# A change to a kernel

A Trainium2 kernel in raw Bass. Each change is traced through the code before it is run; then its result is given, and at the end why.

## The inputs

From the reference program:

~~~python
D_MODEL = 1024
BATCH = 1
SEQ = 256
DEPTH = 1
DEC_BATCH = 8
DEC_SEQ = 8
PAST_LEN = 2048
PAGE_SIZE = 128
LRU_WIDTH = D_MODEL
LRU_HEADS = 16
LRU_BLOCK = LRU_WIDTH // LRU_HEADS
LRU_C = 8.0
CONV_A_WIDTH = 4
SC_WIDTH = D_MODEL
CONV_B_WIDTH = 3
IN_WIDTH = 2 * LRU_WIDTH + 3 * SC_WIDTH + 2 * D_MODEL
N_EXPERTS = 32
TOP_K = 4
D_FF = D_MODEL
SWIGLU_LIMIT = 7.0
SWIGLU_ALPHA = 1.702
MOE_BLOCK = 128
LN_EPS = 1e-5
DEEPNORM_ALPHA = (2.0 * DEPTH) ** 0.25
DEEPNORM_BETA = (8.0 * DEPTH) ** -0.25
kernel_name = "hawk_shortconv_moe_deepnorm_step"
_drawn_inputs = setup_inputs
def setup_inputs(seed: int = 0) -> dict:
    key = jax.random.key(seed)
    ks = jax.random.split(key, 26)
    nrm = lambda k, shape, scale: scale * jax.random.normal(k, shape, jnp.float32)
    u = jax.random.uniform(ks[9], (DEPTH, LRU_WIDTH), jnp.float32, 0.9, 0.999)
    a0 = u ** (1.0 / LRU_C)
    lru_lambda = jnp.log(a0) - jnp.log1p(-a0)
    return {
        "x_prompt": nrm(ks[0], (BATCH, SEQ, D_MODEL), 1.0),
        "x_sample": nrm(ks[1], (DEC_BATCH, DEC_SEQ, D_MODEL), 1.0),
        "state_rglru_h": nrm(ks[2], (DEPTH, DEC_BATCH, LRU_WIDTH), 0.5),
        "state_rglru_conv": nrm(ks[3], (DEPTH, DEC_BATCH, CONV_A_WIDTH - 1, LRU_WIDTH), 1.0),
        "state_shortconv": nrm(ks[4], (DEPTH, DEC_BATCH, CONV_B_WIDTH - 1, SC_WIDTH), 1.0),
        "w_in": nrm(ks[5], (DEPTH, D_MODEL, IN_WIDTH), D_MODEL ** -0.5),
        "b_in": nrm(ks[6], (DEPTH, IN_WIDTH), 0.02),
        "conv_a_w": nrm(ks[7], (DEPTH, CONV_A_WIDTH, LRU_WIDTH), CONV_A_WIDTH ** -0.5),
        "conv_a_b": nrm(ks[8], (DEPTH, LRU_WIDTH), 0.02),
        "lru_wa": nrm(ks[10], (DEPTH, LRU_HEADS, LRU_BLOCK, LRU_BLOCK), LRU_BLOCK ** -0.5),
        "lru_ba": nrm(ks[11], (DEPTH, LRU_WIDTH), 0.02),
        "lru_wx": nrm(ks[12], (DEPTH, LRU_HEADS, LRU_BLOCK, LRU_BLOCK), LRU_BLOCK ** -0.5),
        "lru_bx": nrm(ks[13], (DEPTH, LRU_WIDTH), 0.02),
        "lru_lambda": lru_lambda,
        "conv_b_w": nrm(ks[14], (DEPTH, CONV_B_WIDTH, SC_WIDTH), CONV_B_WIDTH ** -0.5),
        "w_out": nrm(ks[15], (DEPTH, D_MODEL, D_MODEL), DEEPNORM_BETA * D_MODEL ** -0.5),
        "ln1_g": 1.0 + nrm(ks[16], (DEPTH, D_MODEL), 0.02),
        "ln1_b": nrm(ks[17], (DEPTH, D_MODEL), 0.02),
        "router_w": nrm(ks[18], (DEPTH, D_MODEL, N_EXPERTS), D_MODEL ** -0.5),
        "router_b": nrm(ks[19], (DEPTH, N_EXPERTS), 0.01),
        "w_gu": nrm(ks[20], (DEPTH, N_EXPERTS, D_MODEL, 2 * D_FF), D_MODEL ** -0.5),
        "b_gu": nrm(ks[21], (DEPTH, N_EXPERTS, 2 * D_FF), 0.02),
        "w_down": nrm(ks[22], (DEPTH, N_EXPERTS, D_FF, D_MODEL), DEEPNORM_BETA * D_FF ** -0.5),
        "b_down": nrm(ks[23], (DEPTH, N_EXPERTS, D_MODEL), 0.02),
        "ln2_g": 1.0 + nrm(ks[24], (DEPTH, D_MODEL), 0.02),
        "ln2_b": nrm(ks[25], (DEPTH, D_MODEL), 0.02),
    }
def setup_inputs(seed=0):
    import zlib
    import numpy as np
    out = dict(_drawn_inputs(seed))
    spreads = {}
    factors = {'lru_ba': 8.0,
     'lru_bx': 7.129,
     'router_b': 3.084,
     'b_gu': 8.0,
     'b_down': 6.379,
     'ln2_g': 2.85,
     'ln2_b': 2.807}
    for name, (base, spread) in spreads.items():
        noise = np.random.default_rng([zlib.crc32(name.encode()), seed]).standard_normal(out[name].shape)
        drawn = base * np.exp(spread * noise) if base else spread * noise
        out[name] = __import__('jax').numpy.asarray(drawn.astype(out[name].dtype))
    for name, factor in factors.items():
        out[name] = (out[name] * factor).astype(out[name].dtype)
    return out
~~~

## The kernel

This version passes the check below. Parts that the changes do not touch are left out, as marked.

~~~python
from contextlib import ExitStack
import concourse.bass as bass
from concourse import mybir
P = 128
D = 1024
KC = D // P
SEQ, DB, DS = 256, 8, 8
NS = DB * DS
T = SEQ + NS
TILES = [(0, P), (P, P), (2 * P, NS)]
IN_W = 7 * D
NP = 7 * KC
# ... lines 13 to 16 left out
NE, TOPK, FF = 32, 4, 1024
ROWS = 64
MAX_EXTRA = T * TOPK // ROWS
NB = (T + ROWS - 1) // ROWS
HALF = 512
# ... lines 22 to 26 left out
CAW, CAB, LBA, LBX, LAM, CBW, BIN = 0, 32, 40, 48, 56, 64, 88
# ... lines 28 to 32 left out
F32R = mybir.dt.float32r
I32 = mybir.dt.int32
# ... lines 35 to 42 stand in the diff
K_DENSE, K_PAIR = 20, 4
class Chain:
    def __init__(self, eng, sem):
        self.eng, self.sem, self.n, self.off = eng, sem, 0, 0
# ... lines 47 to 50 left out
def hybrid_layer(nc, x_prompt, x_sample, state_h, state_conv, state_sc, w_in, b_in, conv_a_w,
                 conv_a_b, lru_wa, lru_ba, lru_wx, lru_bx, lru_lambda, conv_b_w, w_out, ln1_g,
                 ln1_b, router_w, router_b, w_gu, b_gu, w_down, b_down, ln2_g, ln2_b,
# ... lines 54 to 56 left out
    with ctx:
        def sb(name, shape, dt=F32):
            return ctx.enter_context(nc.sbuf_tensor(name, shape, dt))
        def sem(name):
            return ctx.enter_context(nc.semaphore(name))
# ... lines 62 to 65 left out
        GU, DN = 0, 10 * slot
        XT, X1 = DN + 8 * slot, DN + 8 * slot + 12 * D
        MID = X1 + 12 * D
        MID_SIZE = 4 * 3776
        at = [MID + MID_SIZE + 2 * slot]
        def place(name, shape, offset, dt=F32):
            return nc.alloc_sbuf_tensor_at(name, shape, dt, offset=base + offset)
        def small_tile(name, shape, dt=F32):
            n = 4
            for d in shape[1:]:
                n *= d
            at[0] += -(-n // 32) * 32
            assert at[0] <= size, at[0] - size
            return place(name, shape, at[0] - -(-n // 32) * 32, dt)
        ring_gu = place("ring_gu", [P, 10, 2 * FF], GU)
        ring_dn = place("ring_dn", [P, 8, 2 * D], DN)
# ... lines 82 to 107 left out
        x_tok = place("x_tok", [P, 3, D], XT)
        x1 = place("x1", [P, 3, D], X1)
        y_acc = x_tok
        wab = x1[:, 0:2, :].rearrange("p a (c n) -> p a c n", c=KC)
        st_rows = x1[:, 2, :]
        x_hi = place("x_hi", [P, KC, T], MID, F32R)
        x_lo = place("x_lo", [P, KC, T], MID + 10 * D, F32R)
# ... lines 115 to 132 stand in the diff
        mv = small_tile("mv", [P, 3, 8])
        small = small_tile("small", [P, 8])
        row_no = small_tile("row_no", [P, 1])
        PS = ctx.enter_context(nc.psum_tensor("PS", [P, 8, HALF], F32))
        tiles = place("tiles", [P, 12 * T + 2 * P], GU + 8 * slot)
        bgt, cgt, vt, gel, tma, tmb, xc, tr, ti, rr, aa, sq = (tiles[:, i * T:(i + 1) * T] for i in range(12))
        wcur = tiles[:, 12 * T:12 * T + 2 * P].rearrange("p (a n) -> p a n", a=2)
# ... lines 140 to 143 left out
        def halves(ap):
            return ap.rearrange("p (a n) -> p a n", a=2)
        def pr(t):
            return t[:, 0:SEQ]
# ... lines 148 to 161 stand in the diff
            assert rat[0] <= D
            return x_tok[:, 2, rat[0] - n:rat[0]]
# ... lines 164 to 175 left out
        oh4 = mid[:, 2240:2624].rearrange("p (t k e) -> p t k e", t=3, k=TOPK)
        og4 = mid[:, 2624:3008].rearrange("p (t k e) -> p t k e", t=3, k=TOPK)
        x_in = sem("x_in")
        prm_in, st_in, wab_in, misc_in, ln_in = (sem(n) for n in
                                                 ("prm_in", "st_in", "wab_in", "misc_in", "ln_in"))
# ... lines 181 to 187 stand in the diff
        const_ok, zero_ok, pool_own = sem("const_ok"), sem("zero_ok"), sem("pool_own")
        x_turned, prm_turned, st_turned = sem("x_turned"), sem("prm_turned"), sem("st_turned")
# ... lines 190 to 197 left out
        so_turned, so_ok = sem("so_turned"), sem("so_ok")
        var_ok, std_ok, x1_ok = sem("var_ok"), sem("std_ok"), sem("x1_ok")
# ... lines 200 to 215 stand in the diff
        block = ctx.enter_context(nc.Block())
        win_v = w_in[0].rearrange("(k p) n -> p k n", p=P)
        wout_v = w_out[0].rearrange("(k p) n -> p k n", p=P)
        slot_out = ring_dn[:, 0:4, :].rearrange("p j (k n) -> p j k n", k=2)
        ln_g, ln_b = ring_dn[:, 6, 0:D], ring_dn[:, 6, D:2 * D]
        ln2g, ln2b = ring_gu[:, OWN, 0:D], ring_gu[:, OWN, D:2 * D]
        @block.sync
        def _(sp):
            def load_piece(q):
                if q >= RING:
                    sp.wait_ge(lo_ok, q - RING + 1)
                col = ORDER[q % 7] * D + (q // 7) * P
# ... lines 228 to 232 left out
            rows = 0
            for src, n in ((conv_a_w, 32), (conv_a_b, 8), (lru_ba, 8), (lru_bx, 8), (lru_lambda, 8), (conv_b_w, 24)):
                v = src[0] if n > 8 else src
                sp.dma_start(vrows[rows:rows + n, 0, :], v.rearrange("a (c p) -> (a c) p", p=P)).then_inc(prm_in, 16)
# ... lines 237 to 254 left out
            sp.dma_start(rb[:, :], router_b[0:1, :].to_broadcast([P, NE])).then_inc(misc_in, 16)
            sp.dma_start(ln_g, ln1_g[0:1, :].to_broadcast([P, D])).then_inc(ln_in, 16)
            sp.dma_start(ln_b, ln1_b[0:1, :].to_broadcast([P, D])).then_inc(ln_in, 16)
            for j in range(4):
                if j < 2:
                    sp.wait_ge(lo_ok, NP - 2 + 2 * j)
# ... lines 261 to 266 stand in the diff
                    sp.wait_ge(gu_used, used)
                sp.dma_start(gu_tile(s, k), src).then_inc(gu_in[gu_slot(s, k)], 16)
            def load_dn(e, s, u):
                sp.dma_start(ring_dn[:, 4 * s + u, :].rearrange("p (k n) -> p k n", k=2),
                             w_down[0, ds(e, 1), 2 * u * P:(2 * u + 2) * P, :]
# ... lines 272 to 274 left out
            sp.wait_ge(block_ok, KC + 1)
# ... lines 276 to 283 stand in the diff
            sp.wait_ge(x1_ok, 3)
# ... lines 285 to 289 left out
            def load_pair(before, experts, early=False):
                for s in range(2):
                    for k in range(KC) if early and s == 0 else (0, *gu_order[:-OWN], *range(1, OWN)):
                        load_gu(experts[s], s, k, before * 16 + (16 + gu_count(0, k) if s == 1 and k >= OWN else
                                                                 gu_count(1 if k >= OWN else s, k)))
                    for u in range(4):
                        sp.wait_ge(dn_used, before * 8 + (4 * s + u + 1))
                        load_dn(experts[s], s, u)
            load_pair(0, [2, 3], early=True)
            with sp.Fori(1, NE // 2 - 1) as before:
                load_pair(before, [2 * before + 2, 2 * before + 3])
            sp.wait_ge(items_ok, 1)
            n_pairs = sp.value_load(pairs[0:1, 0:1], min_val=NE // 2, max_val=(NE + MAX_EXTRA) // 2)
            with sp.If(n_pairs > NE // 2):
                with sp.Fori(NE // 2 - 1, n_pairs - 1) as before:
                    ea = sp.value_load(items[0:1, 0, ds(2 * before + 2, 1)], min_val=0, max_val=NE - 1)
                    eb = sp.value_load(items[0:1, 0, ds(2 * before + 3, 1)], min_val=0, max_val=NE - 1)
                    load_pair(before, [ea, eb])
            sp.wait_ge(gu_used, n_pairs * 16)
            sp.dma_start(ln2g, ln2_g[0:1, :].to_broadcast([P, D])).then_inc(ln2_in, 16)
            sp.dma_start(ln2b, ln2_b[0:1, :].to_broadcast([P, D])).then_inc(ln2_in, 16)
            for q, (t, _) in enumerate(LAST_SUMS):
                t0, n = TILES[t]
# ... lines 313 to 316 left out
                dst = y_prompt[0, t0:t0 + n, :] if t < 2 else y_sample.rearrange("b s d -> (b s) d")
                sp.dma_start(dst, x1[0:n, t, :]).then_inc(out_sem, 16)
            sp.wait_ge(out_sem, 48)
        @block.gpsimd
        def _(pool):
            pool.memset(ident[:, :], 0.0).then_inc(pool_own, 1)
            pool.memset(upper[:, :], 1.0).then_inc(pool_own, 1)
            pool.memset(ones[:, :], 1.0).then_inc(const_ok, 1)
# ... lines 325 to 334 left out
            with pool.Fori(0, KC // PB) as g:
                for q in range(7 * PB):
                    pool.wait_ge(hi_ok, g * (7 * PB) + (q + 1))
                    pool.tensor_tensor(w_lo[:, q % RING], raw[:, q % RING], w_hi[:, q % RING].bitcast(F32),
                                       ALU.subtract).then_inc(lo_ok, 1)
            for q, (t, _) in enumerate(LAST_SUMS[:2]):
                n = TILES[t][1]
                pool.wait_ge(scaled_ok, q + 1)
                pool.tensor_tensor(x1[0:n, t, :], x1[0:n, t, :], ln2g[0:n, :], ALU.mult).then_inc(pool_own, 1)
                pool.wait_ge(pool_own, q + 3)
                pool.tensor_tensor(x1[0:n, t, :], x1[0:n, t, :], ln2b[0:n, :], ALU.add).then_inc(out_ok, 1)
        @block.scalar
        def _(act):
            def split_high(q):
# ... lines 349 to 351 left out
                act.activation(w_hi[:, q % RING], raw[:, q % RING], ACT.Copy).then_inc(hi_ok, 1)
            split_high(0)
            for k in range(KC):
                act.wait_ge(x_turned, k + 1)
                act.activation(x_hi[:, k, :], PS[:, k % 6, 0:T], ACT.Copy).then_inc(proj_taken, 1)
            split_high(1)
            act.wait_ge(prm_turned, 1)
            act.activation(prm, PS[:, 6, 0:NPRM], ACT.Copy).then_inc(gates_taken, 1)
# ... lines 360 to 364 left out
            act.activation(spt[:, 0, :], spt[:, 1, :], ACT.Exp, scale=-1.0).then_inc(prm_ok, 1)
            act.wait_ge(prm_ok, 3)
            for q in range(NP):
                c, j = q // 7, q % 7
                m = ORDER[j]
                bias = prm[:, BIN + m * KC + c:BIN + m * KC + c + 1]
# ... lines 371 to 374 left out
                if m == XA:
                    act.wait_ge(xa_free, c + 1)
                    act.activation(xa_p[:, 3:259], pr(ps), ACT.Identity, bias=bias)
                    act.activation(xa_s[:, :, 3:11], sm(ps), ACT.Identity, bias=bias).then_inc(proj_taken, 1)
                elif m in (CG, V, BG):
                    if m == CG:
                        act.wait_ge(block_ok, c + 1)
                    act.activation({CG: cgt, V: vt, BG: bgt}[m], ps, ACT.Identity, bias=bias).then_inc(proj_taken, 1)
                elif m == GA:
                    act.activation(gel, ps, ACT.Gelu_apprx_tanh, bias=bias).then_inc(proj_taken, 1)
                else:
                    dst, o = (tma, c) if m == MA else (tmb, KC + c)
                    act.activation(dst, ps, ACT.Tanh, bias=bhalf[:, o:o + 1], scale=0.5).then_inc(proj_taken, 1)
                if j == 6:
# ... lines 389 to 391 left out
                    act.activation(tr, PS[:, 6, 0:T], ACT.Tanh, bias=ghalf[:, c:c + 1], scale=0.5)\
                       .then_inc(gates_taken, 1)
                    act.wait_ge(gates_taken, 2 * c + 4)
                    act.activation(tr, tr, ACT.Tanh, bias=sp2[:, c:c + 1], scale=sp2[:, c:c + 1]).then_inc(t_ok, 1)
                    act.wait_ge(t_ok, c + 1)
                    act.activation(sq, tr, ACT.Sqrt).then_inc(sq_ok, 1)
            def turned(q):
                t0, n = TILES[T_ORDER[q]]
# ... lines 400 to 402 left out
                    src = PS[:, b:b + 2, :].rearrange("p a (k m) -> p (a k) m", m=P)
# ... lines 404 to 411 stand in the diff
                act.activation(mv[0:n, t, 3:4], mv[0:n, t, 2:3], ACT.Sqrt).then_inc(std_ok, 1)
# ... lines 413 to 416 left out
            act.activation(so_rows.rearrange("r (a n) -> r a n", a=2), PS[0:54, 6:8, :], ACT.Copy)\
# ... lines 418 to 421 left out
            for dst, n in ((h_prompt[0], 1), (h_sample[0], 8), (conv_prompt[0, 0], 3),
                           (conv_sample[0].rearrange("b j d -> (b j) d"), 24), (sc_prompt[0, 0], 2),
                           (sc_sample[0].rearrange("b j d -> (b j) d"), 16)):
                act.dma_start(dst, so_rows[row:row + n, :]).then_inc(so_out, 16)
# ... lines 426 to 433 stand in the diff
            def take_xgT(count):
                act.wait_ge(tx_done, count)
                act.activation(xgT_f, PS[:, TB, :], ACT.Copy).then_inc(xgT_ok, 1)
            take_xg(1)
            take_xgT(1)
            act.wait_ge(items_ok, 1)
            n_pairs = act.value_load(pairs[0:1, 0:1], min_val=NE // 2, max_val=(NE + MAX_EXTRA) // 2)
            with act.Fori(0, n_pairs) as p:
                for s in range(2):
# ... lines 443 to 462 stand in the diff
        @block.tensor
        def _(pe):
            mm = pe.matmul
            def keep_busy(n, bank):
                for _ in range(n):
                    mm(PS[:, bank, 0:P], ones[:, :], ones[:, :], start=True, stop=True)
# ... lines 469 to 481 left out
            pe.transpose(PS[:, 6, BIN:NPRM], vrows[0:7 * KC, 1, :], ident[0:7 * KC, 0:7 * KC]).then_inc(prm_turned, 1)
# ... lines 483 to 487 left out
            with pe.Fori(0, KC // PB) as g:
                for q in range(7 * PB):
# ... lines 490 to 499 left out
                    if j == 6:
# ... lines 501 to 503 left out
                        for a in range(2):
                            mm(PS[:, 6 + a, 0:T], wcur[:, a, :], xc, start=True, stop=True).then_inc(gates_done, 1)
            pe.wait_ge(proj_taken, KC + 7 * KC)
            def project(t, a, ks):
                t0, n = TILES[t]
# ... lines 509 to 534 left out
            def logits(q):
                t = T_ORDER[q]
                t0, n = TILES[t]
# ... lines 538 to 557 left out
            for t in range(4):
                terms = [(ones, u) for u in range(min(t, 3))] + ([(upper, t)] if t < 3 else [])
                for q, (m, u) in enumerate(terms):
# ... lines 561 to 571 stand in the diff
                    for a in range(2):
                        last = mm(PS[64 * a:64 * a + 64, XB, :], onehot[0:n, t, :],
                                  x1[0:n, t, a * HALF:(a + 1) * HALF], start=(t == 0), stop=(t == 2))
                last.then_inc(xg_done, 1)
            def turn(src, done):
# ... lines 577 to 593 stand in the diff
            for a in range(2):
                last = mm(PS[0:1, 5, 128 + a * NE:128 + (a + 1) * NE], tabc[:, a:a + 1], ident[:, 0:NE],
                          start=True, stop=True)
            last.then_inc(tab_done, 1)
            keep_busy(2, 1)
# ... lines 599 to 612 stand in the diff
                            for a in range(2):
                                last = mm(PS[64 * a:64 * a + 64, b, :], xgT[:, k % 4, k // 4, :],
# ... lines 615 to 640 stand in the diff
                            pe.wait_ge(dn_in[u], p * 16 + 16)
# ... lines 642 to 672 stand in the diff
            dve.memset(xa_p[:, 0:3], 0.0).then_inc(xa_free, 1)
            link(dve.memset(cv_p[:, 0:2], 0.0))
            for k in range(KC):
                dve.wait_ge(proj_taken, k + 1)
                dve.tensor_tensor(x_lo[:, k, :], PS[:, k % 6, 0:T], x_hi[:, k, :].bitcast(F32), ALU.subtract)\
# ... lines 678 to 698 left out
            dve.memset(small[:, :], 0.0).then_inc(block_ok, 1)
            def par(col, c):
                return prm[:, ds(c + col, 1)]
            def stt(out, in0, scalar, in1, op0, op1):
                return dve.scalar_tensor_tensor(out=out, in0=in0, scalar=scalar, in1=in1, op0=op0, op1=op1)
            dve.wait_ge(wab_in, 64)
            with dve.Fori(0, KC) as c:
# ... lines 706 to 753 left out
                link(dve.tensor_tensor(small[:, :], sm(aa)[:, :, 0], state(0, 8), ALU.mult))
                dve.memset(sm(aa)[:, :, 0], 0.0)
                link(dve.tensor_tensor(sm(ti)[:, :, 0], sm(ti)[:, :, 0], small[:, :], ALU.add))
# ... lines 757 to 760 left out
                dve.tensor_tensor(mixT[:, ds(c, 1), :].rearrange("p a t -> p (a t)"), tma, tmb, ALU.add)\
                   .then_inc(block_ok, 1)
                assert link.n - start == K_DENSE, link.n - start
# ... lines 764 to 769 stand in the diff
                link(dve.bn_aggr(mv[0:n, t, 0:2], stat[0:n, t, :, :]))
                dve.tensor_scalar(mv[0:n, t, 2:3], mv[0:n, t, 1:2], (4 if count < 3 else 1) * EPS, None, ALU.add)\
                   .then_inc(var_ok, 1)
                dve.wait_ge(var_ok, count + 1)
                if b is not None:
                    stt(halves(x1[0:n, t, :]), src, mv[0:n, t, 0:1], halves(g[0:n, :]), ALU.subtract, ALU.mult)
                dve.wait_ge(std_ok, count + 1)
                v, r, w = (mv[0:n, t, k:k + 1] for k in (2, 4, 5))
                link(dve.reciprocal(r, mv[0:n, t, 3:4]))
                link(stt(w, r, v, r, ALU.mult, ALU.mult))
# ... lines 780 to 785 left out
            for q, t in enumerate(T_ORDER):
                n = TILES[t][1]
                for h in range(2):
                    dve.wait_ge(wout_done, 1 if t == 2 else 2 * t + 2 + h)
                    cols = slice(h * HALF, (h + 1) * HALF)
                    if t == 2 and h == 1:
                        dve.wait_ge(shifted, 1)
                        mixed = x1[0:n, t, cols]
                    else:
                        mixed = PS[0:n, 2 * t + h, :]
                    link(stt(x1[0:n, t, cols], x_tok[0:n, t, cols], 2 * ALPHA, mixed, ALU.mult, ALU.add))
                    statistics(t, n, halves(x1[0:n, t, :]), h)
                normalise(t, n, halves(x1[0:n, t, :]), q, ln_g, ln_b).then_inc(x1_ok, 1)
# ... lines 799 to 806 stand in the diff
            dve.tensor_tensor(lg[:, 0:2, :], PS[:, 4, 0:2 * NE].rearrange("p (t e) -> p t e", t=2),
                              rb[:, :].unsqueeze(1).to_broadcast([P, 2, NE]), ALU.add)
            link(dve.tensor_copy(small[:, 0:1], ones[:, 0:1]))
# ... lines 810 to 829 left out
            link(dve.tensor_tensor(ek, ek, es.unsqueeze(2).to_broadcast([P, 3, TOPK]), ALU.mult))
            for t in range(3):
                last = dve.tensor_tensor(og4[:, t], oh4[:, t],
                                         ek[:, t, :].unsqueeze(2).to_broadcast([P, TOPK, NE]), ALU.mult)
            link(last)
# ... lines 835 to 841 stand in the diff
            link(dve.tensor_scalar(posm[:, :, :], posm[:, :, :], -1.0, None, ALU.add))
# ... lines 843 to 856 stand in the diff
            link(dve.tensor_tensor_scan(incl, ones[:, 0:NE], ext, 0.0, ALU.mult, ALU.add))
            link(dve.tensor_tensor(excl, incl, ext, ALU.subtract))
            link(dve.tensor_scalar(low, excl, row_no[:, 0:1], None, ALU.is_le))
            link(stt(hit, incl, row_no[:, 0:1], low, ALU.is_gt, ALU.mult))
            dve.tensor_tensor(tab[:, 0, :], hit, iota[:, 0:NE], ALU.mult)
            link(stt(low, excl, row_no[:, 0:1], hit, ALU.subtract, ALU.mult))
            link(stt(tab[:, 1, :], hit, float(NB - 1), low, ALU.mult, ALU.add))
            dve.tensor_reduce(tabc, tab, AX_X, ALU.add).then_inc(tab_ok, 1)
            link(dve.tensor_scalar(prf[0:1, 0:10], iota[0:1, 0:20:2], incl[0:1, NE - 1:NE], None, ALU.is_lt))
# ... lines 866 to 928 stand in the diff
                    normalise(t, n, y, q + 3, None, None).then_inc(spread_ok, 1)
                else:
                    normalise(t, n, y, q + 3, ln2g, ln2b).then_inc(last_ok, 1)
_INS = ["x_prompt", "x_sample", "state_rglru_h", "state_rglru_conv", "state_shortconv", "w_in", "b_in", "conv_a_w",
        "conv_a_b", "lru_wa", "lru_ba", "lru_wx", "lru_bx", "lru_lambda", "conv_b_w", "w_out", "ln1_g", "ln1_b",
        "router_w", "router_b", "w_gu", "b_gu", "w_down", "b_down", "ln2_g", "ln2_b"]
_OUTS = [(1, SEQ, D), (DB, DS, D), (1, 1, D), (1, 1, 3, D), (1, 1, 2, D), (1, DB, D), (1, DB, 3, D), (1, DB, 2, D)]
# ... lines 936 to 951 left out
~~~

## The check

Each version is built for the chip and then run in the instruction-level simulator with its race detector on. The run must end, and the outputs must be finite and agree with the reference within bounds. A version can fail by a data race, a semaphore race, a deadlock, NaN or inf, wrong values, a read of memory that it has not written, or a refusal by the build. The simulator fills memory that was never written with NaN and refuses most reads of bytes that still belong to an earlier tile.

## Change 1, to the kernel above

~~~diff
--- before.py
+++ after.py
@@ -35,8 +35,6 @@
 U32 = mybir.dt.uint32
 ds = bass.ds
 XB, TB, CB = 2, 3, (4, 6, 4)
-BIAS_SUMS = ((1, 6), (0, 4), (2, 2))
-BIAS_AT = NE // 4
 LAST_SUMS = ((1, 6), (0, 4), (2, 0))
 T_ORDER = (2, 0, 1)
 XT_BANK = {2: 5, 0: 0, 1: 2}
@@ -115,18 +113,21 @@
         mixT = place("mixT", [P, KC, T], MID + 20 * D)
         xT = place("xT", [P, KC, T], MID)
         so_rows = x_tok[0:54, 0, :]
-        brow = place("brow", [2 * NE, 2 * FF], MID + MID_SIZE)
-        bgu, bdn, gT = brow[0:NE, :], brow[NE:2 * NE, 0:D], brow[NE:2 * NE, D:D + T]
+        bias4 = place("bias4", [P, 3, HALF], MID + 28 * HALF, F32R)
+        onehot = place("onehot", [P, 3, ROWS], MID + 20 * D)
+        posT4 = place("posT4", [P, T], MID + 20 * D + 12 * ROWS, F32R)
         ident = small_tile("ident", [P, P])
         upper = small_tile("upper", [P, P])
         ones = small_tile("ones", [P, P])
         iota = small_tile("iota", [P, (NB + 1) * ROWS])
         rw = small_tile("rw", [P, KC, NE])
+        esel4 = place("esel4", [P, 2, 2, ROWS], at[0] - 4 * KC * NE, F32R)
         rb = small_tile("rb", [P, NE])
         posm = small_tile("posm", [P, 3, NE])
         gate = small_tile("gate", [P, 3, NE])
-        gateh = small_tile("gateh", [P, 3, NE])
-        gt_sb = small_tile("gt_sb", [P, 2, T])
+        onehotT = small_tile("onehotT", [P, 2, T], F32R)
+        where4 = small_tile("where4", [P, 2, NE])
+        row_at = small_tile("row_at", [P, NB + 1])
         items = small_tile("items", [1, 2, 64], I32)
         pairs = small_tile("pairs", [1, 4], I32)
         stat = small_tile("stat", [P, 3, 2, 6])
@@ -148,14 +149,15 @@
         def sm(t):
             return t[:, SEQ:T].rearrange("p (b s) -> p b s", b=DB)
         mid = place("mid", [P, MID_SIZE // 4], MID)
-        xg_sb, xgT_f, y_sb = (mid[:, i * HALF:(i + 1) * HALF] for i in range(3))
+        xg_sb, xgT_f = (mid[:, i * HALF:(i + 1) * HALF] for i in range(2))
+        y_hi = place("y_hi", [P, HALF], MID + 8 * HALF, F32R)
+        y_lo = place("y_lo", [P, HALF], MID + 12 * HALF, F32R)
         hT_f = xg_sb
         xgT = xgT_f.rearrange("p (j a r) -> p j a r", j=4, a=2)
         hT = hT_f.rearrange("p (j a r) -> p j a r", j=4, a=2)
-        onehot = mid[:, 1536:1728].rearrange("p (t r) -> p t r", t=3)
-        cgate = mid[:, 1728:2112].rearrange("p (t a r) -> p t a r", t=3, a=2)
-        esel = mid[0:NE, 2112:2240].rearrange("p (s r) -> p s r", s=2)
-        gm, th, up = (mid[:, 2240 + i * HALF:2240 + (i + 1) * HALF] for i in range(3))
+        gm, th, up = (mid[:, i * HALF:(i + 1) * HALF] for i in range(4, 7))
+        bias_raw = mid[:, 4 * HALF:7 * HALF]
+        pos4 = mid[:, 2240:2240 + 3 * P].rearrange("p (t a h e) -> p t a h e", t=3, a=2, h=2)
         rat = [0]
         def route(n):
             rat[0] += n
@@ -181,7 +183,7 @@
         raw_in = [sem(f"raw_in{j}") for j in range(RING)]
         hi_ok, lo_ok = sem("hi_ok"), sem("lo_ok")
         wout_in = [sem(f"wout_in{j}") for j in range(4)]
-        bias_in = sem("bias_in")
+        bias_in, bias_hi, bias_ok = sem("bias_in"), sem("bias_hi"), sem("bias_ok")
         ln2_in = sem("ln2_in")
         gu_in = [sem(f"gu_in{k}") for k in range(KC + OWN)]
         dn_in = [sem(f"dn_in{k}") for k in range(8)]
@@ -200,16 +202,15 @@
         x1_turned, x1T_ok, lg_done, lg_taken = (sem(n) for n in ("x1_turned", "x1T_ok", "lg_done", "lg_taken"))
         top_ok, exp_ok = sem("top_ok"), sem("exp_ok")
         mask_ok, rank_done, gate_ok = sem("mask_ok"), sem("rank_done"), sem("gate_ok")
-        g_turned, gT_ok = sem("g_turned"), sem("gT_ok")
+        pos_ok, pos_turned, posT_ok = sem("pos_ok"), sem("pos_turned"), sem("posT_ok")
         tab_ok, tab_done, items_ok = sem("tab_ok"), sem("tab_done"), sem("items_ok")
-        oh_ok, cg_ok = sem("oh_ok"), sem("cg_ok")
+        oh_ok = sem("oh_ok")
         xg_done, xg_ok, tx_done, xgT_ok = (sem(n) for n in ("xg_done", "xg_ok", "tx_done", "xgT_ok"))
-        gt_done, gt_ok = sem("gt_done"), sem("gt_ok")
+        spread_done, ohT_ok = sem("spread_done"), sem("ohT_ok")
         gu_used, dn_used = sem("gu_used"), sem("dn_used")
-        gm_ok, th_ok, h_ok, ht_done, hT_ok, y_ok = (
-            sem(n) for n in ("gm_ok", "th_ok", "h_ok", "ht_done", "hT_ok", "y_ok"))
+        gm_ok, th_ok, h_ok, ht_done, hT_ok, yhi_ok, ylo_ok = (
+            sem(n) for n in ("gm_ok", "th_ok", "h_ok", "ht_done", "hT_ok", "yhi_ok", "ylo_ok"))
         c_done, c_taken = sem("c_done"), sem("c_taken")
-        bias_done, bias_taken = sem("bias_done"), sem("bias_taken")
         spread_ok, scaled_ok = sem("spread_ok"), sem("scaled_ok")
         out_ok, last_ok, out_sem, so_out = sem("out_ok"), sem("last_ok"), sem("out_sem"), sem("so_out")
         dve_own, dve_end = sem("dve_own"), sem("dve_end")
@@ -261,6 +262,13 @@
                 else:
                     sp.wait_ge(proj_done, NP - 6 + 2 * j)
                 sp.dma_start(slot_out[:, j], wout_v[:, 2 * j:2 * j + 2, :]).then_inc(wout_in[j], 16)
+            for a in range(2):
+                for h in range(2):
+                    rows = slice(64 * a + 32 * h, 64 * a + 32 * h + NE)
+                    sp.dma_start(bias_raw[rows, 0:2 * HALF].rearrange("p (b n) -> p b n", b=2),
+                                 b_gu[0].rearrange("e (b a n) -> a e b n", a=2, b=2)[a]).then_inc(bias_in, 16)
+                    sp.dma_start(bias_raw[rows, 2 * HALF:3 * HALF],
+                                 b_down[0, :, a * HALF:(a + 1) * HALF]).then_inc(bias_in, 16)
             def load_gu(e, s, k, used=None):
                 src = w_gu[0, ds(e, 1), k * P:(k + 1) * P, :].rearrange("a p n -> p (a n)")
                 if used is not None:
@@ -276,8 +284,6 @@
             load_gu(1, 1, 0)
             load_gu(1, 1, 1)
             sp.wait_ge(wout_done, 5)
-            sp.dma_start(bdn, b_down[0]).then_inc(bias_in, 16)
-            sp.dma_start(bgu, b_gu[0]).then_inc(bias_in, 16)
             for u in range(4):
                 load_dn(0, 0, u)
             load_gu(1, 1, 2)
@@ -404,8 +410,11 @@
                 else:
                     src = PS[:, b, :].rearrange("p (k m) -> p k m", m=n)
                 act.activation(xT[:, :, t0:t0 + n], src, ACT.Copy).then_inc(x1T_ok, 1)
+            act.wait_ge(bias_in, 128)
+            act.activation(bias4[:, :, :].rearrange("p b n -> p (b n)"), bias_raw, ACT.Copy).then_inc(bias_hi, 1)
             act.wait_ge(wout_done, 1)
             act.activation(x1[0:NS, 2, HALF:D], PS[64:64 + NS, 4, :], ACT.Copy).then_inc(shifted, 1)
+            act.wait_ge(bias_ok, 1)
             for q, t in enumerate(T_ORDER):
                 n = TILES[t][1]
                 act.wait_ge(var_ok, q + 1)
@@ -426,8 +435,8 @@
                 row += n
             act.wait_ge(top_ok, 1)
             act.activation(ek, ek, ACT.Exp).then_inc(exp_ok, 1)
-            act.wait_ge(g_turned, 1)
-            act.activation(gT, PS[0:NE, 6, 0:T], ACT.Copy).then_inc(gT_ok, 1)
+            act.wait_ge(pos_turned, 1)
+            act.activation(posT4[:, :], PS[:, 6, 0:T], ACT.Copy).then_inc(posT_ok, 1)
             def take_xg(count):
                 act.wait_ge(xg_done, count)
                 act.activation(xg_sb, PS[:, XB, :], ACT.Copy).then_inc(xg_ok, 1)
@@ -443,20 +452,18 @@
                     act.wait_ge(gm_ok, p * 2 + (s + 1))
                     act.activation(th, gm, ACT.Tanh, scale=SW_ALPHA / 2).then_inc(th_ok, 1)
                     take_xg(p * 2 + (s + 2))
-                    act.wait_ge(gt_done, p * 2 + (s + 1))
-                    act.activation(gt_sb[:, s, :], PS[:, TB, 0:T], ACT.Copy).then_inc(gt_ok, 1)
                     take_xgT(p * 2 + (s + 2))
                     act.wait_ge(ht_done, p * 2 + (s + 1))
                     act.activation(hT_f, PS[:, TB, :], ACT.Copy).then_inc(hT_ok, 1)
                     act.wait_ge(dn_used, p * 8 + (4 * s + 4))
-                    act.activation(y_sb, PS[:, XB, :], ACT.Copy).then_inc(y_ok, 1)
+                    act.activation(y_hi[:, :], PS[:, XB, :], ACT.Copy).then_inc(yhi_ok, 1)
             for q, (t, bank) in enumerate(LAST_SUMS):
                 n = TILES[t][1]
                 act.wait_ge(var_ok, q + 4)
                 act.activation(mv[0:n, t, 3:4], mv[0:n, t, 2:3], ACT.Sqrt).then_inc(std_ok, 1)
                 if q < 2:
                     act.wait_ge(spread_ok, q + 1)
-                    act.activation(halves(x1[0:n, t, :]), PS[0:n, bank:bank + 2, :], ACT.Identity, bias=mv[0:n, t, 6:7],
+                    act.activation(x1[0:n, t, :], y_acc[0:n, t, :], ACT.Identity, bias=mv[0:n, t, 6:7],
                                    scale=mv[0:n, t, 4:5])\
                        .then_inc(scaled_ok, 1)
             act.wait_ge(so_out, 96)
@@ -561,11 +568,7 @@
                     last = mm(PS[:, 5, t * NE:(t + 1) * NE], m[:, :], mask[:, u, :],
                               start=(q == 0), stop=(q == len(terms) - 1))
             last.then_inc(rank_done, 1)
-            pe.wait_ge(gate_ok, 1)
             pe.wait_ge(so_ok, 1)
-            for t, (t0, n) in enumerate(TILES):
-                last = pe.transpose(PS[0:NE, 6, t0:t0 + n], gate[0:n, t, :], ident[0:n, 0:n])
-            last.then_inc(g_turned, 1)
             def gather(count):
                 pe.wait_ge(oh_ok, count)
                 for t, (t0, n) in enumerate(TILES):
@@ -577,17 +580,13 @@
                 for j in range(4):
                     last = pe.transpose(PS[:, TB, j * P:(j + 1) * P], src[:, j * P:(j + 1) * P], ident[:, :])
                 last.then_inc(done, 1)
-            def combine(t, par):
+            def combine(t, par, bank):
                 t0, n = TILES[t]
-                for a in range(2):
-                    last = mm(PS[0:n, CB[t] + a, :], gt_sb[64 * a:64 * a + 64, par, t0:t0 + n],
-                              y_sb[64 * a:64 * a + 64, :], start=True, stop=True)
+                for y in (y_hi, y_lo):
+                    for a in range(2):
+                        last = mm(PS[0:n, bank + a, :], onehotT[64 * a:64 * a + 64, par, t0:t0 + n],
+                                  y[64 * a:64 * a + 64, :], start=(y is y_hi), stop=(y is y_lo))
                 last.then_inc(c_done, 1)
-            def down_bias(t, b):
-                t0, n = TILES[t]
-                for a in range(2):
-                    last = mm(PS[0:n, b + a, :], gT[:, t0:t0 + n], bdn[:, a * HALF:(a + 1) * HALF], start=True, stop=True)
-                last.then_inc(bias_done, 1)
             keep_busy(6, 1)
             gather(1)
             pe.wait_ge(tab_ok, 1)
@@ -599,14 +598,17 @@
             pe.wait_ge(xg_ok, 1)
             turn(xg_sb, tx_done)
             keep_busy(2, 1)
-            pe.wait_ge(bias_in, 32)
-            def one_pair(p, biased):
+            pe.wait_ge(pos_ok, 1)
+            for t, (t0, n) in enumerate(TILES):
+                last = pe.transpose(PS[:, 6, t0:t0 + n], pos4[0:n, t], ident[0:n, 0:n])
+            last.then_inc(pos_turned, 1)
+            pe.wait_ge(bias_ok, 1)
+            def one_pair(p):
                 for s in range(2):
                     pe.wait_ge(xgT_ok, p * 2 + (s + 1))
+                    sel = esel4[:, s].rearrange("p a r -> p (a r)")
                     for b in range(2):
-                        for a in range(2):
-                            mm(PS[64 * a:64 * a + 64, b, :], esel[:, s, :],
-                               bgu[:, (2 * b + a) * HALF:(2 * b + a + 1) * HALF], start=True, stop=False)
+                        mm(PS[:, b, :], sel, bias4[:, b, :], start=True, stop=False)
                     for k in gu_order:
                         pe.wait_ge(gu_in[gu_slot(s, k)], p * 16 + 16 if k < OWN else p * 32 + (16 * s + 16))
                         for b in range(2):
@@ -615,26 +617,22 @@
                                           gu_tile(s, k)[:, (2 * b + a) * HALF:(2 * b + a + 1) * HALF],
                                           start=False, stop=(k == gu_order[-1]))
                         last.then_inc(gu_used, 1)
-                    pe.wait_ge(y_ok, p * 2 + (s + 1))
+                    mm(PS[:, TB, 0:T], sel, posT4[:, :], start=True, stop=True).then_inc(spread_done, 1)
+                    pe.wait_ge(ylo_ok, p * 2 + (s + 1))
                     pe.wait_ge(c_taken, p * 6 + (3 * s + 3))
-                    if biased:
-                        pe.wait_ge(bias_taken, 3)
                     gather(p * 2 + (s + 2))
-                    pe.wait_ge(cg_ok, p * 2 + (s + 1))
-                    for t, (t0, n) in enumerate(TILES):
-                        last = pe.transpose(PS[:, TB, t0:t0 + n], cgate[0:n, t, :, :], ident[0:n, 0:n])
-                    last.then_inc(gt_done, 1)
-                    combine(2, 1 - s)
-                    pe.wait_ge(gt_ok, p * 2 + (s + 2))
+                    combine(2, 1 - s, CB[2])
+                    pe.wait_ge(ohT_ok, p * 2 + (s + 2))
                     pe.wait_ge(xg_ok, p * 2 + (s + 2))
                     turn(xg_sb, tx_done)
-                    combine(1, 1 - s)
+                    combine(1, 1 - s, CB[1])
                     pe.wait_ge(xgT_ok, p * 2 + (s + 2))
                     pe.wait_ge(h_ok, p * 2 + (s + 1))
                     turn(up, ht_done)
                     pe.wait_ge(c_taken, p * 6 + (3 * s + 4))
-                    combine(0, 1 - s)
+                    combine(0, 1 - s, CB[0])
                     pe.wait_ge(hT_ok, p * 2 + (s + 1))
+                    mm(PS[:, XB, :], sel, bias4[:, 2, :], start=True, stop=False)
                     for k in range(KC):
                         u = 4 * s + k // 2
                         if k % 2 == 0:
@@ -642,31 +640,18 @@
                         for a in range(2):
                             o = (k % 2) * D + a * HALF
                             last = mm(PS[64 * a:64 * a + 64, XB, :], hT[:, k % 4, k // 4, :],
-                                      ring_dn[:, u, o:o + HALF], start=(k == 0), stop=(k == KC - 1))
+                                      ring_dn[:, u, o:o + HALF], start=False, stop=(k == KC - 1))
                         if k % 2 == 1:
                             last.then_inc(dn_used, 1)
-            pe.wait_ge(gT_ok, 1)
-            with pe.Fori(0, BIAS_AT) as p:
-                one_pair(p, False)
-            pe.wait_ge(y_ok, 2 * BIAS_AT + 1)
-            pe.wait_ge(c_taken, 6 * BIAS_AT + 3)
-            for t, b in BIAS_SUMS:
-                down_bias(t, b)
+            pe.wait_ge(posT_ok, 1)
             pe.wait_ge(items_ok, 1)
             n_pairs = pe.value_load(pairs[0:1, 0:1], min_val=NE // 2, max_val=(NE + MAX_EXTRA) // 2)
-            with pe.Fori(BIAS_AT, n_pairs) as p:
-                one_pair(p, True)
+            with pe.Fori(0, n_pairs) as p:
+                one_pair(p)
             pe.wait_ge(c_taken, n_pairs * 6 + 3)
+            pe.wait_ge(ylo_ok, n_pairs * 2 + 1)
             for t, b in LAST_SUMS:
-                t0, n = TILES[t]
-                for a in range(2):
-                    mm(PS[0:n, b + a, :], ident[:, 0:n], y_acc[:, t, a * HALF:(a + 1) * HALF], start=True, stop=False)
-                if (t, b) == LAST_SUMS[0]:
-                    pe.wait_ge(y_ok, n_pairs * 2 + 1)
-                for a in range(2):
-                    last = mm(PS[0:n, b + a, :], gt_sb[64 * a:64 * a + 64, 1, t0:t0 + n],
-                              y_sb[64 * a:64 * a + 64, :], start=False, stop=True)
-                last.then_inc(c_done, 1)
+                combine(t, 1, b)
         @block.vector
         def _(dve):
             link = Chain(dve, dve_own)
@@ -764,6 +749,12 @@
                 link.n = start
                 link.off = off
             link.off = KC * K_DENSE
+            dve.wait_ge(bias_hi, 1)
+            for a in range(2):
+                rows = slice(64 * a + 32, 64 * a + 64)
+                whole = bias4[rows, :, :].rearrange("p b n -> p (b n)")
+                last = dve.tensor_tensor(whole, bias_raw[rows, :], whole.bitcast(F32), ALU.subtract)
+            last.then_inc(bias_ok, 1)
             def statistics(t, n, src, h):
                 link(dve.bn_stats(stat[0:n, t, h, :], src[:, h, :]))
             def normalise(t, n, src, count, g, b):
@@ -799,8 +790,14 @@
             dve.wait_ge(wout_done, 5)
             dve.memset(lg[:, 2, :], 0.0)
             dve.memset(items[0:1, :, :], 0.0).then_inc(zero_ok, 1)
+            id4 = ident[:, :].rearrange("p (a h e) -> p a h e", a=2, h=2)
+            dve.tensor_tensor(where4[:, :, :], id4[:, :, 0, :], id4[:, :, 1, :], ALU.add)
+            for a in range(2):
+                rows = slice(a * ROWS, (a + 1) * ROWS)
+                dve.tensor_scalar(row_at[rows, :], iota[rows, 0:(NB + 1) * ROWS:ROWS], row_no[rows, 0:1],
+                                  float(-a * ROWS), ALU.add, ALU.add)
             dve.wait_ge(zero_ok, 2)
-            dve.tensor_copy(items[0:1, 0, 0:NE], iota[0:1, 0:NE])
+            dve.tensor_copy(items[0:1, 0, 1:NE + 1], iota[0:1, 0:NE])
             dve.wait_ge(lg_done, 1)
             dve.wait_ge(misc_in, 32)
             dve.wait_ge(x1_ok, 3)
@@ -835,7 +832,8 @@
             link(dve.tensor_reduce(gate[:, :, :], og4.rearrange("p t k e -> p t e k"), AX_X, ALU.add))
             dve.memset(gate[NS:P, 2, :], 0.0).then_inc(gate_ok, 1)
             dve.wait_ge(gate_ok, 1)
-            dve.tensor_scalar(gateh[:, :, :], gate[:, :, :], 0.5, None, ALU.mult)
+            link(dve.tensor_scalar(gate[:, :, :], gate[:, :, :], 0.5, None, ALU.mult))
+            dve.memset(pos4, 0.0)
             dve.wait_ge(rank_done, 1)
             dve.tensor_copy(cnt, PS[:, 5, 3 * NE:4 * NE])
             link(stt(posm[:, :, :], PS[:, 5, 0:3 * NE].rearrange("p (t e) -> p t e", t=3), 1.0, mask, ALU.add, ALU.mult))
@@ -843,14 +841,11 @@
             def pick(e, b, par):
                 for t in range(3):
                     dve.tensor_scalar(onehot[:, t, :], iota[:, ds(b * ROWS, ROWS)], posm[:, t, ds(e, 1)], None, ALU.is_equal)
-                dve.tensor_copy(esel[:, par, :], ident[0:NE, ds(e, 1)].to_broadcast([NE, ROWS])).then_inc(oh_ok, 1)
-            def weigh(e, b):
-                for t in range(3):
-                    last = dve.tensor_scalar(cgate[:, t, :, :],
-                                             iota[:, ds(b * ROWS, ROWS)].unsqueeze(1).to_broadcast([P, 2, ROWS]),
-                                             posm[:, t, ds(e, 1)], gateh[:, t, ds(e, 1)], ALU.is_equal, ALU.mult)
-                last.then_inc(cg_ok, 1)
+                dve.tensor_copy(esel4[:, par], where4[:, :, ds(e, 1)].to_broadcast([P, 2, ROWS])).then_inc(oh_ok, 1)
             pick(0, 0, 0)
+            for h in range(2):
+                last = dve.tensor_copy(pos4[:, :, h, 0, :], posm[:, :, :])
+            last.then_inc(pos_ok, 1)
             link(dve.tensor_scalar(ext, cnt, float(ROWS), None, ALU.is_gt))
             for b in range(2, NB):
                 link(stt(ext, cnt, float(b * ROWS), ext, ALU.is_gt, ALU.add))
@@ -866,63 +861,65 @@
             link(dve.tensor_reduce(prf[0:1, 10:11], prf[0:1, 0:10], AX_X, ALU.add))
             dve.tensor_scalar(pairs[0:1, 0:1], prf[0:1, 10:11], float(NE // 2), None, ALU.add)
             dve.wait_ge(tab_done, 1)
-            dve.tensor_copy(items[0:1, 0, NE:2 * NE], PS[0:1, 5, 128:128 + NE])
-            dve.tensor_scalar(items[0:1, 1, NE:2 * NE], PS[0:1, 5, 128 + NE:128 + 2 * NE], -1.0, float(NB),
+            dve.tensor_copy(items[0:1, 0, NE + 1:2 * NE], PS[0:1, 5, 128:128 + NE - 1])
+            dve.tensor_scalar(items[0:1, 1, NE + 1:2 * NE], PS[0:1, 5, 128 + NE:128 + 2 * NE - 1], -1.0, float(NB),
                               ALU.mult, ALU.add).then_inc(items_ok, 1)
-            dve.memset(gt_sb[:, 1, :], 0.0).then_inc(gt_ok, 1)
-            dve.memset(y_sb, 0.0).then_inc(y_ok, 1)
-            weigh(0, 0)
-            def add(t, count, bank):
+            dve.memset(onehotT[:, 1, :].bitcast(F32), 0.0).then_inc(ohT_ok, 1)
+            dve.memset(y_hi[:, :].bitcast(F32), 0.0)
+            dve.memset(y_lo[:, :].bitcast(F32), 0.0).then_inc(ylo_ok, 1)
+            def add(t, e, count, bank):
                 n = TILES[t][1]
                 dve.wait_ge(c_done, count)
-                dve.tensor_tensor(halves(y_acc[0:n, t, :]), halves(y_acc[0:n, t, :]),
-                                  PS[0:n, bank:bank + 2, :], ALU.add).then_inc(c_taken, 1)
+                return stt(halves(y_acc[0:n, t, :]), PS[0:n, bank:bank + 2, :], gate[0:n, t, ds(e, 1)],
+                           halves(y_acc[0:n, t, :]), ALU.mult, ALU.add)
+            def expert(i):
+                return dve.value_load(items[0:1, 0, ds(i, 1)], min_val=0, max_val=NE - 1)
+            def part(i):
+                return dve.value_load(items[0:1, 1, ds(i, 1)], min_val=0, max_val=NB)
             dve.wait_ge(so_out, 96)
             dve.wait_ge(items_ok, 1)
             link(dve.memset(y_acc[NS:P, 2, :], 0.0))
             for t, (t0, n) in enumerate(TILES):
                 dve.tensor_scalar(y_acc[0:n, t, :], x1[0:n, t, :], ALPHA, None, ALU.mult).then_inc(c_taken, 1)
+            def low_part(count):
+                dve.wait_ge(yhi_ok, count)
+                dve.tensor_tensor(y_lo[:, :], PS[:, XB, :], y_hi[:, :].bitcast(F32), ALU.subtract).then_inc(ylo_ok, 1)
             def one_pair(p):
                 start, off = link.n, link.off
                 link.off = p * K_PAIR + off
                 for s in range(2):
-                    e = dve.value_load(items[0:1, 0, ds(p * 2 + (s + 1), 1)], min_val=0, max_val=NE - 1)
-                    b = dve.value_load(items[0:1, 1, ds(p * 2 + (s + 1), 1)], min_val=0, max_val=NB)
+                    e, b = expert(p * 2 + (s + 2)), part(p * 2 + (s + 2))
+                    before, b_now = expert(p * 2 + s), part(p * 2 + (s + 1))
+                    if s == 1:
+                        low_part(p * 2 + s)
                     dve.wait_ge(xg_done, p * 2 + (s + 1))
                     pick(e, b, 1 - s)
                     dve.wait_ge(gu_used, p * 16 + (8 * s + 8))
                     dve.tensor_scalar(gm, PS[:, 0, :], LIMIT, None, ALU.min).then_inc(gm_ok, 1)
                     link(dve.tensor_scalar(up, PS[:, 1, :], LIMIT, -LIMIT, ALU.min, ALU.max))
+                    dve.wait_ge(spread_done, p * 2 + (s + 1))
+                    dve.tensor_scalar(onehotT[:, s, :], PS[:, TB, 0:T], row_at[:, ds(b_now, 1)], None, ALU.is_equal)\
+                       .then_inc(ohT_ok, 1)
                     dve.wait_ge(th_ok, p * 2 + (s + 1))
                     link(stt(th, th, 1.0, gm, ALU.add, ALU.mult))
                     stt(up, up, 1.0, th, ALU.add, ALU.mult).then_inc(h_ok, 1)
                     dve.wait_ge(c_taken, p * 6 + (3 * s + 3))
                     for q, t in enumerate((2, 1, 0)):
-                        add(t, p * 6 + (3 * s + q + 1), CB[t])
-                    dve.wait_ge(gt_done, p * 2 + (s + 1))
-                    weigh(e, b)
+                        add(t, before, p * 6 + (3 * s + q + 1), CB[t]).then_inc(c_taken, 1)
+                low_part(p * 2 + 2)
                 assert link.n - start == K_PAIR, link.n - start
                 link.n = start
                 link.off = off
-            with dve.Fori(0, BIAS_AT) as p:
-                one_pair(p)
-            dve.wait_ge(c_taken, 6 * BIAS_AT + 3)
-            for q, (t, bank) in enumerate(BIAS_SUMS):
-                n = TILES[t][1]
-                dve.wait_ge(bias_done, q + 1)
-                dve.tensor_tensor(halves(y_acc[0:n, t, :]), halves(y_acc[0:n, t, :]),
-                                  PS[0:n, bank:bank + 2, :], ALU.add).then_inc(bias_taken, 1)
-            dve.wait_ge(bias_taken, 3)
             n_pairs = dve.value_load(pairs[0:1, 0:1], min_val=NE // 2, max_val=(NE + MAX_EXTRA) // 2)
-            with dve.Fori(BIAS_AT, n_pairs) as p:
+            with dve.Fori(0, n_pairs) as p:
                 one_pair(p)
             dve.wait_ge(ln2_in, 32)
             link = Chain(dve, dve_end)
+            e_end = expert(n_pairs * 2)
             for q, (t, bank) in enumerate(LAST_SUMS):
                 n = TILES[t][1]
-                dve.wait_ge(c_done, n_pairs * 6 + (q + 1))
-                link(dve.tensor_copy(small[:, 1:2], ones[:, 0:1]))
-                y = PS[0:n, bank:bank + 2, :]
+                link(add(t, e_end, n_pairs * 6 + (q + 1), bank))
+                y = halves(y_acc[0:n, t, :])
                 for h in range(2):
                     statistics(t, n, y, h)
                 if q < 2:
~~~

### Trace

1. The hunks in order.
 - Constants: BIAS_SUMS and BIAS_AT go.
 - Layout: brow, gateh, gt_sb, cgate, esel and y_sb go. bias4, onehot, posT4, esel4 (over rw), onehotT, where4, row_at, y_hi, y_lo, bias_raw and pos4 come.
 - Semaphores: the g/gT/gt/cg/y/bias_done set goes. bias_hi, bias_ok, pos_*, spread_done, ohT_ok, yhi_ok and ylo_ok come.
 - sync: eight bias DMAs into bias_raw, before x1 is formed.
 - scalar: rounds bias4, copies posT4, writes y_hi, and the last scaling reads y_acc.
 - tensor: position transposes in bank 6; bias matmuls through `sel` in banks 0, 1 and XB; spread into TB; combine sums y_hi and y_lo.
 - vector: bias low parts, where4, row_at, halved gate, shifted items, `add` weighted by gate, `low_part`.

2. Layout, relative to MID in bytes. xT 0–10240, x_lo 10240–20480, mixT 20480–30720. bias_raw is 8192–14336, bias4 14336–20480, onehot 20480–21248, posT4 21248–22528. Do the bias DMAs hit live x_lo? They follow the j = 3 wait `proj_done, NP - 6 + 2 * j` = NP, so the projections have finished. Does xT overwrite bias_raw (8192–10240) early? scalar waits `bias_ok, 1` before the square roots that x1 needs, so xT comes later. esel4 lies on the 1024 bytes of rw and is first written after lg_done and rank_done. These close. Other users of floats 3584–3776 of mid may be in left-out lines.

3. Bias DMA count: 2 × 2 × 2 × 16 = 128, matching `act.wait_ge(bias_in, 128)`. Source column (2b + a)·512 + n goes to row 64a + 32h + e, which agrees with the removed `bgu` indexing. Rows h = 0 keep the rounded value. Rows h = 1 become raw minus rounded, in place, with both inputs on quadrant 1 or 3. where4[p, a, e] is 1 at p = 64a + e and p = 64a + 32 + e. So `sel` yields hi + lo = exactly the raw bias, times 1.

4. Positions: pos4 receives posm in h = 0 for each a, with zero in h = 1. Its floats 2240–2624 are those of oh4, whose last printed reader is the og4 product, finished by `link(last)`. `sel` therefore delivers posm to rows (a, r). row_at is 64·b + p − 64a, so the comparison is right. iota supplies 6 columns, 0 to 320, which NB + 1 = 6 fits. How row_no and iota are ordered before this earlier read rests on left-out lines.

5. TB bank: spread at iteration i = 2p + s follows the hT_ok wait of iteration i − 1. ohT_ok is 1 + (i + 1) = i + 2 after the comparison, and PE waits for i + 2 before `turn(xg_sb, tx_done)`. At i = 0 combine uses onehotT[:, 1], zeroed before the ylo_ok increment. Vector's queue is strict FIFO, and the following `ylo_ok` is the wait PE holds. Closed.

6. y_hi, y_lo and XB: scalar copies after dn_used, vector subtracts after yhi_ok, PE gathers after ylo_ok ≥ i + 1. The initial increment gives 1 at i = 0, one more per item gives 32 before i = 31, and the end waits for 33 with n_pairs = 16. scalar and vector never read XB together. Is esel4[:, 1−s] rewritten while the previous down bias reads it? low_part at the start of s = 1 and at the end of the pair waits on yhi_ok, which follows that down group. Closed.

7. Cycle search: vector needs xg_done i + 1 (made earlier), gu_used, spread_done, th_ok, then c_done. PE's combine needs c_taken 3 + 3i, and combine(0) needs one more, given by the add of t = 2. No cycle. Links per pair are still 2 × 2 = 4 = K_PAIR.

8. Items: work item j now sits at index j + 1. Iteration i reads `before` at i, part at i + 1 and next at i + 2, with a maximum of 53 below 64. These agree. sync, however, is unchanged: `items[0:1, 0, ds(2 * before + 2, 1)]` at before = 15 reads index 32, which now holds expert 31, while work item 32 is at 33. Extra pairs would load the wrong weights. That branch runs only for n_pairs > 16, i.e. some expert above 64 tokens. The mean is 320·4/32 = 40, so it may well not run on these inputs.

9. Values through the gate. `link(stt(th, th, 1.0, gm, ...))` gives (tanh + 1)·gm = 2·gm·sigmoid(1.702·gm). Multiplying by (up + 1) gives 2h. The hT_f and y_hi copies have no scale, so down yields 2·W·h. The removed code used gateh = gate/2 for this term and the full gate for b_down through gT. Now the gate is halved: `link(dve.tensor_scalar(gate[:, :, :], gate[:, :, :], 0.5, ...))`. Is b_down doubled to match?

10. `mm(PS[:, XB, :], sel, bias4[:, 2, :], start=True, stop=False)` adds b_down once to 2·W·h. bias4[:, 2] comes from the single unscaled Copy of all three blocks and its remainder, and step 3 gives factor 1. `add` then multiplies the whole by gate/2. The result is gate·W·h + gate·b_down/2: every routed token loses half its down bias.

11. Size: b_down has scale 0.02 × 6.379 ≈ 0.13. Half of that, weighted over four gates, is about 0.035 per element. After the norm (std near 1.2) and ln2_g near 2.85 it is about 0.08 in every y output, broad and systematic. The bounds are not printed, but an f32 kernel that splits values into high and low parts suggests they are tighter than this.

12. Weighing: orderings, banks and counts close where printed. The halved down bias is certain on every schedule and finite. The unshifted items read in sync is a second, data-dependent route to wrong values. The forecast is a run that ends with finite outputs, y_prompt and y_sample off from the reference.

Verdict before the run: it gives wrong values (chance of passing: 5 in 100).

### Result

The version deadlocked.

~~~text
DeadlockException: Deadlock detected!
simulate(): machine quiescent with 36 timeline(s) still parked — deadlock:
  core 0 I-1340: parked on SemWait { wait: SyncWait { sync_type: semaphore, id: 175, ant_name: Some("pos_turned"), wait_mode: sem_ge_imm, wait_value: Some(1), wait_reg: None }, receive_overhead_ns: 8 }
  core 0 I-2490: parked on SemWait { wait: SyncWait { sync_type: semaphore, id: 182, ant_name: Some("xg_ok"), wait_mode: sem_ge_imm, wait_value: Some(1), wait_reg: None }, receive_overhead_ns: 29 }
[cut]
~~~

## Trying a fix

The cut message shows I-1340 parked on `pos_turned` 1 and I-2490 on `xg_ok` 1. By the code, scalar waits for `pos_turned` before `take_xg(1)`, the source of `xg_ok` 1. The tensor engine waits for `xg_ok` 1 before the `pos4` transposes, the source of `pos_turned`. The change's early `act.wait_ge(pos_turned, 1)` closes this cycle. A repair must let scalar serve the first gather and turn first. Moving its wait and copy below `take_xgT(1)` matches the tensor order and keeps that overlap. Two faults stand behind it. Steps 9 and 10: `2Wh + b_down` times half a gate halves `b_down`, so here the bias matmul is to enter twice. Step 8: sync's extra item indices must be `2 * before + 3` and `+ 4`.

~~~diff
--- before.py
+++ after.py
@@ -309,6 +309,6 @@
             with sp.If(n_pairs > NE // 2):
                 with sp.Fori(NE // 2 - 1, n_pairs - 1) as before:
-                    ea = sp.value_load(items[0:1, 0, ds(2 * before + 2, 1)], min_val=0, max_val=NE - 1)
-                    eb = sp.value_load(items[0:1, 0, ds(2 * before + 3, 1)], min_val=0, max_val=NE - 1)
+                    ea = sp.value_load(items[0:1, 0, ds(2 * before + 3, 1)], min_val=0, max_val=NE - 1)
+                    eb = sp.value_load(items[0:1, 0, ds(2 * before + 4, 1)], min_val=0, max_val=NE - 1)
                     load_pair(before, [ea, eb])
             sp.wait_ge(gu_used, n_pairs * 16)
@@ -436,6 +436,4 @@
             act.wait_ge(top_ok, 1)
             act.activation(ek, ek, ACT.Exp).then_inc(exp_ok, 1)
-            act.wait_ge(pos_turned, 1)
-            act.activation(posT4[:, :], PS[:, 6, 0:T], ACT.Copy).then_inc(posT_ok, 1)
             def take_xg(count):
                 act.wait_ge(xg_done, count)
@@ -446,4 +444,6 @@
             take_xg(1)
             take_xgT(1)
+            act.wait_ge(pos_turned, 1)
+            act.activation(posT4[:, :], PS[:, 6, 0:T], ACT.Copy).then_inc(posT_ok, 1)
             act.wait_ge(items_ok, 1)
             n_pairs = act.value_load(pairs[0:1, 0:1], min_val=NE // 2, max_val=(NE + MAX_EXTRA) // 2)
@@ -634,4 +634,5 @@
                     pe.wait_ge(hT_ok, p * 2 + (s + 1))
                     mm(PS[:, XB, :], sel, bias4[:, 2, :], start=True, stop=False)
+                    mm(PS[:, XB, :], sel, bias4[:, 2, :], start=False, stop=False)
                     for k in range(KC):
                         u = 4 * s + k // 2
~~~

Both engines now meet in one order: `xg_ok`, `tx_done`, `pos_turned`, `posT_ok`. Bank 6 is not reused by a combine before the tensor engine has waited for `posT_ok`. The second bias matmul gives `2Wh + 2 * b_down`, which half the gate restores, and changes no count. The largest sync index is 52, below 64. What remains is a race or an overlap through left-out lines in the pair loop, which the deadlock kept scalar and the tensor engine from reaching. Chance of passing: 77 in 100.

The patched version passed the check.

The run confirms that the patched version ends with values in bounds; it was not run on a chip. The patch cures the cycle; scalar's posT4 copy no longer precedes the first gather's copies. "A repair must let scalar serve the first gather and turn first" is false: moving tensor's `pe.wait_ge(pos_ok, 1)` and transposes above its `xg_ok` wait also breaks it. The bias and item-index hunks were not tested alone.

## Why change 1 failed

An engine's queue runs in order. If two queues each wait for an increment that stands behind the other's wait, and nothing else gives those increments, neither wait can ever be met. In the earlier passing kernel tensor gave `g_turned` before `gather(1)`, so scalar's wait at that place was safe. The Trainium skill's page on debugging hangs names an unsatisfiable set of semaphore waits as a cause, so a chip would be expected to hang too (not run).

The trace in hindsight. Step 7 went wrong. It finds "No cycle" after following only the semaphores inside the pair loop, and assumes that the loop is reached. No step set the prologues side by side, although step 1 listed scalar "copies posT4" and tensor "position transposes in bank 6". Step 12's "orderings, banks and counts close where printed" falls with it, and so do its claim that the halved down bias is certain on every schedule, since the cycle stops scalar and the tensor engine before the pair loop on every schedule, and its forecast of a run that ends with finite outputs.

Steps 8, 9 and 10 hold by the code. The patched version mends both faults that they found, and neither was reached in the failing run. No run had either fault by itself, so the size estimated in step 11 was not measured.

To carry over. When a handshake between two in-order engine queues moves past other work on one queue, list both queues' waits and increments from that point to the loop. An increment queued behind another wait is harmless by itself. Check that this other wait does not need, directly or through a third queue, an increment queued behind the first wait.
